# A change to a kernel

A Trainium2 kernel in Tile. Each change is traced through the code before it is run; then its result is given, and at the end why.

## The inputs

From the reference program:

~~~python
D_MODEL = 1024
BATCH = 1
SEQ = 256
DEPTH = 2
ATT_HEAD_DIM = 64
ATT_HEADS = D_MODEL // ATT_HEAD_DIM
ATT_WIDTH = ATT_HEADS * ATT_HEAD_DIM
ROT_DIM = ATT_HEAD_DIM // 4
ROPE_THETA = 500000.0
MOBA_BLOCK = 256
MOBA_TOPK = 3
MOBA_Q_CHUNK = 16
SSM_EXPAND = 2
D_INNER = SSM_EXPAND * D_MODEL
SSM_HEAD_DIM = 64
SSM_HEADS = D_INNER // SSM_HEAD_DIM
SSM_GROUPS = 8
SSM_STATE = 128
SSM_CONV = 4
SSM_CHUNK = 256
XBC_DIM = D_INNER + 2 * SSM_GROUPS * SSM_STATE
D_FF = 4 * D_MODEL
ALPHA = (2 * DEPTH) ** 0.25
BETA = (8 * DEPTH) ** -0.25
LN_EPS = 1e-5
RMS_EPS = 1e-5
IN_SPLITS = (ATT_WIDTH, ATT_WIDTH, ATT_WIDTH, D_INNER, XBC_DIM, SSM_HEADS, D_MODEL, D_MODEL)
IN_WIDTH = sum(IN_SPLITS)
kernel_name = 'moba_ssd_gated_hybrid_deepnorm'
_drawn_inputs = setup_inputs
def setup_inputs(seed: int = 0) -> dict:
    key = jax.random.key(seed)
    ks = jax.random.split(key, 20)
    f32 = jnp.float32
    def nrm(k, shape, scale):
        return jax.random.normal(k, shape, f32) * scale
    x = jax.random.normal(ks[0], (BATCH, SEQ, D_MODEL), f32)
    start = jax.random.randint(ks[1], (BATCH, 1), 0, 1024)
    positions = (start + jnp.arange(SEQ)[None, :]).astype(jnp.int32)
    ln1_g = 1.0 + nrm(ks[2], (DEPTH, D_MODEL), 0.02)
    ln1_b = nrm(ks[3], (DEPTH, D_MODEL), 0.02)
    w_in = nrm(ks[4], (DEPTH, D_MODEL, IN_WIDTH), D_MODEL ** -0.5)
    conv_w = nrm(ks[5], (DEPTH, SSM_CONV, XBC_DIM), SSM_CONV ** -0.5)
    conv_b = nrm(ks[6], (DEPTH, XBC_DIM), 0.01)
    u = jax.random.uniform(ks[7], (DEPTH, SSM_HEADS), f32)
    dt0 = jnp.exp(u * (math.log(0.1) - math.log(0.001)) + math.log(0.001))
    dt_bias = dt0 + jnp.log(-jnp.expm1(-dt0))
    a_log = jnp.log(jax.random.uniform(ks[8], (DEPTH, SSM_HEADS), f32, 1.0, 16.0))
    d_skip = 1.0 + nrm(ks[9], (DEPTH, SSM_HEADS), 0.1)
    ssm_norm_w = 1.0 + nrm(ks[10], (DEPTH, D_INNER), 0.02)
    w_attn_proj = nrm(ks[11], (DEPTH, ATT_WIDTH, D_MODEL), BETA * ATT_WIDTH ** -0.5)
    w_ssm_proj = nrm(ks[12], (DEPTH, D_INNER, D_MODEL), BETA * D_INNER ** -0.5)
    w_out = nrm(ks[13], (DEPTH, D_MODEL, D_MODEL), BETA * D_MODEL ** -0.5)
    ln2_g = 1.0 + nrm(ks[14], (DEPTH, D_MODEL), 0.02)
    ln2_b = nrm(ks[15], (DEPTH, D_MODEL), 0.02)
    w_up = nrm(ks[16], (DEPTH, D_MODEL, D_FF), D_MODEL ** -0.5)
    w_down = nrm(ks[17], (DEPTH, D_FF, D_MODEL), BETA * D_FF ** -0.5)
    return {'x': x, 'positions': positions, 'ln1_g': ln1_g, 'ln1_b': ln1_b, 'w_in': w_in,
            'conv_w': conv_w, 'conv_b': conv_b, 'dt_bias': dt_bias, 'a_log': a_log,
            'd_skip': d_skip, 'ssm_norm_w': ssm_norm_w, 'w_attn_proj': w_attn_proj,
            'w_ssm_proj': w_ssm_proj, 'w_out': w_out, 'ln2_g': ln2_g, 'ln2_b': ln2_b,
            'w_up': w_up, 'w_down': w_down}
def setup_inputs(seed=0):
    import zlib
    import numpy as np
    out = dict(_drawn_inputs(seed))
    spreads = {}
    factors = {'conv_b': 8.0, 'd_skip': 5.714, 'ssm_norm_w': 22.735, 'w_attn_proj': 3.102}
    for name, (base, spread) in spreads.items():
        noise = np.random.default_rng([zlib.crc32(name.encode()), seed]).standard_normal(out[name].shape)
        drawn = base * np.exp(spread * noise) if base else spread * noise
        out[name] = __import__('jax').numpy.asarray(drawn.astype(out[name].dtype))
    for name, factor in factors.items():
        out[name] = (out[name] * factor).astype(out[name].dtype)
    return out
~~~

## The kernel

This version passes the check below. Parts that the changes do not touch are left out, as marked.

~~~python
import math
from collections import defaultdict
from contextlib import ExitStack
import numpy as np
import concourse.bass as bass
import concourse.tile as tile
from concourse import mybir
from concourse._compat import with_exitstack
F32 = mybir.dt.float32
F32R = mybir.dt.float32r
I32 = mybir.dt.int32
AF = mybir.ActivationFunctionType
OP = mybir.AluOpType
D = 1024
S = 256
DEPTH = 2
ALPHA = float(np.float32((2 * DEPTH) ** 0.25))
EPS = 1e-5
NEG = -1.0e30
KD = D // 128
CHUNK = 512
NP = 32 * 5 + 16 + 16
HALVES = 185
HALF = 1024
KF = 32
SLOTS = 370
LATE = 79
U_BUFS = 31
Y_BUFS = 4
LOAD_AHEAD = 8
LOW_AHEAD = 4
START = -10
WARM = 10
SS0, SS_STRIDE = 72, 6.75
SS_AT = tuple(int(SS0 + SS_STRIDE * (2 * g + 1)) + 6 for g in range(8))
AT_S = (98, 111, 118, 125, 132, 138, 145, 152)
AT_V = (111, 125, 132, 138, 145, 152, 159, 165)
def _bcast_rows(ap, offset, n):
    return bass.AP(tensor=ap.tensor, offset=ap.offset + offset, ap=[[0, 128], [1, n]])
def _two_pi_pieces(n, bits):
    rest = 2.0 * math.pi
    out = []
    for _ in range(n):
        if rest == 0.0:
            break
        e = math.floor(math.log2(abs(rest)))
        q = 2.0 ** (e - bits + 1)
        p = round(rest / q) * q
        out.append(p)
        rest -= p
    return out
@with_exitstack
def trunk(ctx: ExitStack, tc: tile.TileContext, x, xT, pos, w, pch, hp, lnp, out):
    nc = tc.nc
    PSUM = bass.MemoryType.PSUM
    consts = ctx.enter_context(tc.tile_pool(name="consts", bufs=1))
    sb = ctx.enter_context(tc.tile_pool(name="sb", bufs=1))
    ps = ctx.enter_context(tc.tile_pool(name="ps", bufs=1, space=PSUM))
    dram = ctx.enter_context(tc.tile_pool(name="dram", bufs=1, space=bass.MemoryType.DRAM))
    ctx.enter_context(tc.manual_schedule())
    slots = {}
# ... lines 62 to 65 left out
    W = {}
    def at(s, fn, *a, **k):
        steps[int(s)].append(lambda: fn(*a, **k))
    busy = set()
    def res(s):
        s = int(s)
        while s in busy:
            s += 1
        busy.add(s)
        return s
    def u_tile(name, dt=F32, shape=(128, 2, CHUNK)):
        return sb.tile(list(shape), dt, name=name, tag="u", bufs=U_BUFS)
    def new_acc(name):
        return ps.tile([128, CHUNK], F32, name=name, tag="acc", bufs=4)
    def new_yav(name):
        return ps.tile([128, CHUNK], F32, name=name, tag="yav", bufs=2)
    def new_tmp(name):
        return ps.tile([128, CHUNK], F32, name=name, tag="tmp", bufs=2)
    raws = {}
    HALVED = ((0, 0), (0, 1), (0, 2))
    def pieces(key, only=None):
        if key not in HALVED:
            return (slice(0, HALF),)
        both = (slice(0, 512), slice(512, HALF))
        return both if only is None else both[only:only + 1]
    def load_half(key, only=None):
        L, h = key
        if key not in raws:
            raws[key] = u_tile(f"raw{L}_{h}", shape=(128, HALF))
        for c in (slice(0, HALF),) if only is None else pieces(key, only):
            nc.sync.dma_start(out=raws[key][:, c], in_=w[L * HALVES + h, :, c])
    def high_half(key, only=None):
        L, h = key
        if key not in W:
            W[key] = u_tile(f"whi{L}_{h}", F32R, (128, HALF))
        for c in pieces(key, only):
            nc.scalar.copy(out=W[key][:, c], in_=raws[key][:, c])
    def low_half(key):
        L, h = key
        lo = u_tile(f"wlo{L}_{h}", F32R, (128, HALF))
        raw = raws.pop(key)
        for c in pieces(key):
            nc.vector.tensor_tensor(out=lo[:, c], in0=raw[:, c], in1=W[key][:, c].bitcast(F32), op=OP.subtract)
        W[key] = (W[key], lo)
    def need(L, h, s, early=None):
        low = s - LOW_AHEAD if early is None else early
        lows[low].append((L, h))
        highs[low - 2].append((L, h))
        loads[low - 2 - LOAD_AHEAD].append((L, h))
    def mm3(o, xh, xl, wh, wl, first, last):
        nc.tensor.matmul(o, xh, wh, start=first, stop=False)
        nc.tensor.matmul(o, xh, wl, start=False, stop=False)
        nc.tensor.matmul(o, xl, wh, start=False, stop=last)
    def cols(base, L, h0, src, alloc, nk=KD, outer_from=None, quiet=False):
        g = {}
        outer_from = nk if outer_from is None else outer_from
        def slot(pairs):
            if "o" not in g:
                g["o"] = alloc()
            for low in range(2):
                for t, k in pairs:
                    wt, c = W[L, h0 + k // 2][low], (k % 2) * CHUNK
                    xh, xl, kk = src(k)
                    for j, x in enumerate((xh, xl)[:2 - low]):
                        nc.tensor.matmul(g["o"][t], x[:, kk, t * 128:t * 128 + 128], wt[:, c:c + CHUNK],
                                         start=(k == 0 and not low and not j), stop=(k == nk - 1 and low == 1))
        s = base
        for k in range(0, outer_from):
            if k % 2 == 0:
                need(L, h0 + k // 2, s)
            slots[s] = (slot, [(0, k), (1, k)])
            s += 1
        for t in range(2):
            for k in range(outer_from, nk, 2):
                if t == 0:
                    need(L, h0 + k // 2, s, base - 12 + k if quiet else None)
                slots[s] = (slot, [(t, k), (t, k + 1)])
                s += 1
        return g
    def acc_pair(name):
        def f():
            f.tile = [new_acc(name + "a"), new_acc(name + "b")]
            return f.tile
        return f
    def yav_pair(name):
        def f():
            f.tile = [new_yav(name + "a"), new_yav(name + "b")]
            return f.tile
        return f
    def rows(base, L, h0, k0, accs, src, outer=False):
        def one(t, n, k):
            wh, wl = W[L, h0 + k - k0]
            xh, xl, kk = src(k)
            mm3(accs()[n, t], xh[:, kk, t * 128:t * 128 + 128], xl[:, kk, t * 128:t * 128 + 128],
                wh[:, n * CHUNK:n * CHUNK + CHUNK], wl[:, n * CHUNK:n * CHUNK + CHUNK], k == 0, k == KF - 1)
        def slot(todo):
            for a in todo:
                one(*a)
# ... lines 164 to 177 left out
    ident = consts.tile([128, 128], F32, name="ident")
# ... lines 179 to 181 left out
    cmask = consts.tile([128, 384], F32, name="cmask")
    amask = consts.tile([128, 256], F32, name="amask")
    mhalf = consts.tile([128, 8], F32, name="mhalf")
    ones = consts.tile([128, 128], F32R, name="ones")
    def late_consts():
        nc.gpsimd.memset(cmask, 1.0)
        nc.gpsimd.memset(amask, 0.0)
        for c in (0, 256):
            nc.gpsimd.affine_select(out=cmask[:, c:c + 128], in_=cmask[:, c:c + 128], pattern=[[1, 128]],
                                    compare_op=OP.is_ge, fill=0.0, base=0, channel_multiplier=-1)
        nc.gpsimd.affine_select(out=amask[:, 128:256], in_=amask[:, 128:256], pattern=[[-1, 128]],
                                compare_op=OP.is_ge, fill=NEG, base=0, channel_multiplier=1)
        nc.gpsimd.memset(mhalf, -0.5)
        nc.vector.tensor_scalar(out=ones, in0=ident, scalar1=0.0, scalar2=1.0, op0=OP.mult, op1=OP.add)
# ... lines 196 to 199 left out
    x_tok = consts.tile([128, 2, D], F32, name="x_tok")
    def new_x(name):
        both = sb.tile([128, KD, 2, S], F32R, name=name, tag="xhl", bufs=1)
        return both[:, :, 0, :], both[:, :, 1, :], both
    X = {}
    X[0] = new_x("x0")
    xraw = {}
    def load_x(j):
        a, n = ((0, 1), (1, 1), (2, 2), (4, 2), (6, 2))[j]
        t = u_tile(f"xraw{j}", shape=(128, n, S))
        nc.sync.dma_start(out=t, in_=xT[:, a:a + n, :])
        xraw[a] = t
    def split_x(k, n):
        src = xraw[k]
        hi, lo = (X[0][i][:, k:k + n, :] for i in range(2))
        nc.scalar.copy(out=hi, in_=src)
        nc.vector.tensor_tensor(out=lo, in0=src, in1=hi.bitcast(F32), op=OP.subtract)
    def load_x_tok():
        nc.sync.dma_start(out=x_tok, in_=x.rearrange("(t p) d -> p t d", p=128))
    cos2 = consts.tile([128, 2, 16], F32, name="cos2")
    sin2 = consts.tile([128, 2, 16], F32, name="sin2")
    R = {}
    def rope_load():
        R["posi"] = consts.tile([128, 2], I32, name="posi")
        nc.gpsimd.dma_start(out=R["posi"], in_=pos)
        R["invf"] = consts.tile([128, 8], F32, name="invf")
        for j in range(8):
            nc.gpsimd.memset(R["invf"][:, j:j + 1], float(np.float32(500000.0 ** (-2.0 * j / 16.0))))
        for n in ("ang", "nrev"):
            R[n] = consts.tile([128, 2, 8], F32, name=n)
    def rope_angles():
        posf = consts.tile([128, 2], F32, name="posf")
        ang, nrev, MAGIC = R["ang"], R["nrev"], 12582912.0
        nc.vector.tensor_copy(posf, R["posi"])
        for t in range(2):
            nc.vector.tensor_scalar(out=ang[:, t, :], in0=R["invf"], scalar1=posf[:, t:t + 1], scalar2=None,
                                    op0=OP.mult)
        nc.vector.tensor_scalar(out=nrev, in0=ang, scalar1=1.0 / (2.0 * math.pi), scalar2=MAGIC,
                                op0=OP.mult, op1=OP.add)
        nc.vector.tensor_scalar(out=nrev, in0=nrev, scalar1=MAGIC, scalar2=None, op0=OP.subtract)
    def rope_reduce(a, b):
        ang, nrev = R["ang"], R["nrev"]
        for p in _two_pi_pieces(8, 6)[a:b]:
            nc.vector.scalar_tensor_tensor(out=ang, in0=nrev, scalar=-p, in1=ang, op0=OP.mult, op1=OP.add)
    def rope_sin():
        ang = R["ang"]
        nc.vector.tensor_scalar(out=ang, in0=ang, scalar1=3.1415925, scalar2=-3.1415925, op0=OP.min, op1=OP.max)
        nc.scalar.activation(sin2[:, :, 8:16], ang, AF.Sin)
    def rope_cos():
        ang, nrev = R["ang"], R["nrev"]
        nc.vector.tensor_scalar(out=sin2[:, :, 0:8], in0=sin2[:, :, 8:16], scalar1=-1.0, scalar2=None, op0=OP.mult)
        nc.vector.scalar_tensor_tensor(out=nrev, in0=ang, scalar=-1.0, in1=ang, op0=OP.mult, op1=OP.min)
        nc.vector.tensor_scalar(out=nrev, in0=nrev, scalar1=math.pi / 2, scalar2=None, op0=OP.add)
        for h in range(2):
            nc.scalar.activation(cos2[:, :, 8 * h:8 * h + 8], nrev, AF.Sin)
    def split_psum(s, hi, lo, src):
        nc.scalar.copy(out=hi, in_=src)
        if s is None:
            nc.vector.tensor_tensor(out=lo, in0=src, in1=hi.bitcast(F32), op=OP.subtract)
            return
        at(s, lambda: nc.vector.tensor_tensor(out=lo, in0=src, in1=hi.bitcast(F32), op=OP.subtract))
    def new_T(name):
        return (u_tile(name + "h", F32R, (128, 4, S)), u_tile(name + "l", F32R, (128, 4, S)))
    def transpose_half(s, dst, src, t, j, name):
        tp = new_tmp(name).rearrange("p (k s) -> p k s", k=4)
        for k in range(4):
            nc.tensor.transpose(tp[:, k, :], src[:, k * 128:k * 128 + 128], ident)
        split_psum(s, dst[0][:, j:j + 4, t * 128:t * 128 + 128], dst[1][:, j:j + 4, t * 128:t * 128 + 128], tp)
    def transpose_pair(src, c, name):
        tp = new_tmp(name).rearrange("p (k s) -> p k s", k=2)
        for k in range(2):
            for t in range(2):
                nc.tensor.transpose(tp[:, k, t * 128:t * 128 + 128],
                                    src[:, t, c + k * 128:c + k * 128 + 128], ident)
        return tp
    def rstd_of(dst, src, n):
        nc.gpsimd.tensor_tensor(out=dst, in0=src, in1=mhalf[:, 0:n], op=OP.pow)
    class Norm:
        def __init__(self, name, mix, gb, xn):
            self.name, self.mix, self.gb, self.xn = name, mix, gb, xn
            self.st, self.mv = {}, {}
        def part(self, t, n, bn=True):
            if n == 0:
                self.st[t] = sb.tile([128, 2, 6], F32, name=f"{self.name}st{t}", tag="st", bufs=3)
                self.mv[t] = sb.tile([128, 5], F32, name=f"{self.name}mv{t}", tag="mv", bufs=3)
            xs = x_tok[:, t, n * CHUNK:n * CHUNK + CHUNK]
            nc.vector.scalar_tensor_tensor(out=xs, in0=xs, scalar=ALPHA, in1=self.mix(n, t),
                                           op0=OP.mult, op1=OP.add)
            if bn:
                self.bn(t, n)
        def bn(self, t, n):
            nc.vector.bn_stats(out=self.st[t][:, n, :], in_=x_tok[:, t, n * CHUNK:n * CHUNK + CHUNK])
        def stats(self, t):
            mv = self.mv[t]
            nc.vector.bn_aggr(out=mv[:, 0:2], in_=self.st[t])
            nc.vector.tensor_scalar(out=mv[:, 2:3], in0=mv[:, 1:2], scalar1=EPS, scalar2=None, op0=OP.add)
            rstd_of(mv[:, 3:4], mv[:, 2:3], 1)
        def scale(self, t, ns=(0, 1)):
            mv, gb = self.mv[t], self.gb()
            for n in ns:
                xs = x_tok[:, t, n * CHUNK:n * CHUNK + CHUNK]
                nc.vector.scalar_tensor_tensor(out=xs, in0=xs, scalar=mv[:, 0:1], in1=gb[n][:, 0, :],
                                               op0=OP.subtract, op1=OP.mult)
                nc.vector.scalar_tensor_tensor(out=xs, in0=xs, scalar=mv[:, 3:4], in1=gb[n][:, 1, :],
                                               op0=OP.mult, op1=OP.add)
        def scale_aside(self, t, n):
            mv, gb = self.mv[t], self.gb()
            xs = x_tok[:, t, n * CHUNK:n * CHUNK + CHUNK]
            nc.vector.scalar_tensor_tensor(out=mv[:, 4:5], in0=mv[:, 0:1], scalar=-1.0, in1=mv[:, 3:4],
                                           op0=OP.mult, op1=OP.mult)
            nc.scalar.activation(xs, xs, AF.Identity, scale=mv[:, 3:4], bias=mv[:, 4:5])
            nc.gpsimd.tensor_tensor(out=xs, in0=xs, in1=gb[n][:, 0, :], op=OP.mult)
            nc.gpsimd.tensor_tensor(out=xs, in0=xs, in1=gb[n][:, 1, :], op=OP.add)
            nc.sync.dma_start(out=out[t * 128:t * 128 + 128, n * CHUNK:n * CHUNK + CHUNK], in_=xs)
        def centre(self, t, n):
            xs = x_tok[:, t, n * CHUNK:n * CHUNK + CHUNK]
            nc.vector.scalar_tensor_tensor(out=xs, in0=xs, scalar=self.mv[t][:, 0:1], in1=self.gb()[n][:, 0, :],
                                           op0=OP.subtract, op1=OP.mult)
        def last(self, t, n, eng):
            xs = x_tok[:, t, n * CHUNK:n * CHUNK + CHUNK]
            nc.vector.scalar_tensor_tensor(out=xs, in0=xs, scalar=self.mv[t][:, 3:4], in1=self.gb()[n][:, 1, :],
                                           op0=OP.mult, op1=OP.add)
            eng.dma_start(out=out[t * 128:t * 128 + 128, n * CHUNK:n * CHUNK + CHUNK], in_=xs)
        def turn(self, t, n):
            transpose_half(None, X[self.xn], x_tok[:, t, n * CHUNK:n * CHUNK + CHUNK], t, 4 * n,
                           f"{self.name}x{t}{n}")
    def load_ln(dst, L, which):
        for n in range(2):
            g = u_tile(f"ln{L}{which}{n}")
            for j in range(2):
                nc.gpsimd.dma_start(out=g[:, j, :], in_=_bcast_rows(
                    lnp, ((L * 2 + which) * 2 + j) * D + n * CHUNK, CHUNK))
            dst.append(g)
    def plan_layer(L):
        B = L * SLOTS
        P = {}
        def load_params():
            P["pc"] = sb.tile([128, NP], F32, name=f"pc{L}", tag="pc", bufs=2)
            nc.gpsimd.dma_start(out=P["pc"], in_=pch[L])
            P["hp"] = sb.tile([128, 2, 32], F32, name=f"hpt{L}", tag="hpt", bufs=2)
            nc.gpsimd.dma_start(out=P["hp"], in_=bass.AP(tensor=hp.tensor, offset=hp.offset + L * 64,
                                                         ap=[[0, 128], [32, 2], [1, 32]]))
        at(B - 40 if L else 1, load_params)
        busy.update(B + v + i for v in AT_S for i in range(2))
        xsrc = lambda k: (X[2 * L][0], X[2 * L][1], k)
        def gemm_ct(o, h, half):
            wh, wl = W[L, h]
            for i in range(4):
                k, c = 4 * half + i, (4 * half + i) * 128
                xh, xl, kk = xsrc(k)
                a, b = wh[:, c:c + 128], wl[:, c:c + 128]
                nc.tensor.matmul(o, a, xh[:, kk, :], start=(k == 0), stop=False)
                nc.tensor.matmul(o, a, xl[:, kk, :], start=False, stop=False)
                nc.tensor.matmul(o, b, xh[:, kk, :], start=False, stop=(k == KD - 1))
        def gemm_ct2(o, h, half, src, k0=None, nh=1):
            wh, wl = W[L, h]
            k0 = 4 * half if k0 is None else k0
            end = k0 + 4 == 8 * nh
            def both():
                for i in range(4):
                    x2, kk = src(k0 + i)
                    nc.tensor.matmul(o, wh[:, (4 * half + i) * 128:(4 * half + i) * 128 + 128],
                                     x2[:, kk].rearrange("p j s -> p (j s)"), start=(k0 + i == 0),
                                     stop=(end and i == 3))
            def left():
                for i in range(4):
                    x2, kk = src(k0 + i)
                    nc.tensor.matmul(o[:, 0:S], wl[:, (4 * half + i) * 128:(4 * half + i) * 128 + 128],
                                     x2[:, kk, 0, :], start=False, stop=False)
            for f in (left, both) if k0 % 8 == 4 else (both, left):
                f()
        def take_right(out, o):
            nc.scalar.copy(out=out, in_=o[:, S:2 * S])
        def add_left(out, o):
            nc.vector.tensor_tensor(out=out, in0=o[:, 0:S], in1=out, op=OP.add)
        def dt_slot(half):
            if half == 0:
                P["dtp"] = new_acc(f"dtp{L}")
            gemm_ct(P["dtp"][:, 0:S], 4, half)
        def dt_evac():
            P["dtc"] = sb.tile([32, S], F32, name=f"dtc{L}", tag="csT", bufs=2)
            nc.scalar.copy(out=P["dtc"], in_=P["dtp"][0:32, 0:S])
        def dt_tok():
            dtp = new_tmp(f"dtt{L}")
            for t in range(2):
                nc.tensor.transpose(dtp[:, t * 32:t * 32 + 32], P["dtc"][:, t * 128:t * 128 + 128],
                                    ident[0:32, 0:32])
            P["dtp"] = dtp
        def dt_softplus():
            hpt, dtp = P["hp"], P["dtp"]
            aneg = sb.tile([128, 32], F32, name=f"aneg{L}", tag="aneg", bufs=1)
            dt = sb.tile([128, 2, 32], F32, name=f"dt{L}", tag="dt", bufs=2)
            dw = sb.tile([128, 4, 64], F32, name=f"dw{L}", tag="dw", bufs=1)
# ... lines 393 to 411 left out
            adt = sb.tile([128, 2, 32], F32, name=f"adt{L}", tag="adt", bufs=1)
            P["adt"] = adt
            nc.vector.tensor_tensor(out=adt, in0=dt, in1=aneg.unsqueeze(1).to_broadcast([128, 2, 32]), op=OP.mult)
        def dt_sums():
            adt = P["adt"]
            csp = new_tmp(f"csp{L}")
            nc.tensor.matmul(csp[0:32, 0:256], adt[:, 0, :], cmask[:, 0:256], start=True, stop=False)
            nc.tensor.matmul(csp[0:32, 128:256], adt[:, 1, :], cmask[:, 0:128], start=False, stop=True)
            csT = sb.tile([32, S], F32, name=f"csT{L}", tag="csT", bufs=2)
            nc.scalar.copy(out=csT, in_=csp[0:32, 0:256])
            P["csT"] = csT
            P["csd"] = dram.tile([32, S], F32, name=f"csd{L}", tag="csd", bufs=2)
            nc.sync.dma_start(out=P["csd"], in_=csT)
        def dt_turn():
            ctp = new_tmp(f"ctp{L}")
            for t in range(2):
                nc.tensor.transpose(ctp[:, t * 32:t * 32 + 32], P["csT"][:, t * 128:t * 128 + 128],
                                    ident[0:32, 0:32])
            cst = sb.tile([128, 2, 32], F32, name=f"cst{L}", tag="cst", bufs=2)
            nc.vector.tensor_copy(cst.rearrange("p t h -> p (t h)"), ctp[:, 0:64])
            P["cst"] = cst
        need(L, 4, B + 8)
        for half in range(2):
            slots[B + 8 + half] = (dt_slot, half)
        at(B + 10, dt_evac)
        at(B + 12, dt_tok)
        at(B + 12, dt_softplus)
        at(B + 17, dt_sums)
        at(B + 27, dt_turn)
        busy.update(B + i for i in (12, 17, 27))
        XB = B + 10
        cacc, c4s = {}, {}
        def conv_slot(i, half):
            if half == 0:
                cacc[i] = new_acc(f"acc_x{L}_{i}")
            gemm_ct(cacc[i][:, 0:S], 5 + i, half)
        def conv_taps(i, first):
            if i % 4 == 0 and first:
                c4s[i // 4] = u_tile(f"cv{L}_{i // 4}", shape=(128, 4, S))
            pc, c, o = P["pc"], c4s[i // 4][:, i % 4, :], cacc[i][:, 0:S]
            q = i * 5
            if first:
                nc.scalar.activation(c, o, AF.Identity, scale=pc[:, q + 3:q + 4], bias=pc[:, q + 4:q + 5])
                return
            for j in range(3):
                d = 3 - j
                nc.vector.scalar_tensor_tensor(out=c[:, d:S], in0=o[:, 0:S - d], scalar=pc[:, q + j:q + j + 1],
                                               in1=c[:, d:S], op0=OP.mult, op1=OP.add)
        def conv_silu(b):
            nc.scalar.activation(c4s[b], c4s[b], AF.Silu)
        xs_t, cbm = {}, {}
        def xs_turn(b, t):
            if t == 0:
                xs_t[b] = u_tile(f"xs{L}{b}")
            tp = new_tmp(f"xtp{L}{b}{t}")
            for i in range(4):
                nc.tensor.transpose(tp[:, i * 128:i * 128 + 128], c4s[b][:, i, t * 128:t * 128 + 128], ident)
            nc.scalar.copy(out=xs_t[b][:, t, :], in_=tp)
        def xs_dt(b, t):
            x = xs_t[b][:, t, :].rearrange("p (h d) -> p h d", h=8)
            nc.gpsimd.tensor_tensor(out=x, in0=x, in1=P["dt"][:, t, 8 * b:8 * b + 8].unsqueeze(2).to_broadcast(
                [128, 8, 64]), op=OP.mult)
        def cb_make(g):
            c4 = c4s[4 + g // 2]
            bt, ct = c4[:, 2 * (g % 2), :], c4[:, 2 * (g % 2) + 1, :]
            cp = new_tmp(f"cbp{L}{g}")
            nc.tensor.matmul(cp[:, 0:256], bt[:, 0:128], ct, start=True, stop=True)
            nc.tensor.matmul(cp[:, 256:384], bt[:, 128:256], ct[:, 128:256], start=True, stop=True)
            cbm[g] = sb.tile([128, 384], F32, name=f"cb{L}{g}", tag="cb", bufs=8)
            nc.vector.tensor_tensor(out=cbm[g], in0=cp[:, 0:384], in1=cmask, op=OP.mult)
        for i in range(32):
            need(L, 5 + i, XB + 2 * i)
            for half in range(2):
                slots[XB + 2 * i + half] = (conv_slot, i, half)
            at(XB + 2 * i + 2, conv_taps, i, True)
            at(XB + 2 * i + 3, conv_taps, i, False)
        for b in range(8):
            r = XB + 8 * b + 8
            at(r + 2, conv_silu, b)
            for j in range(2):
                if b < 4:
                    e = res(r + 7 + j)
                    at(e, xs_turn, b, j)
                    at(e, xs_dt, b, j)
                else:
                    at(res(r + 5 + j), cb_make, 2 * (b - 4) + j)
        T = {}
        def qk_evac(which, c, f):
            tk = T[which + "s", c] = u_tile(f"{which}s{L}{c}")
            for t in range(2):
                nc.scalar.copy(out=tk[:, t, :], in_=f.tile[t])
        def qk_rope(which, c):
            tk = T[which + "s", c]
            rt = sb.tile([128, 2, 8, 16], F32, name=f"{which}r{L}{c}", tag="rope", bufs=1)
            t4 = tk.rearrange("p t (h d) -> p t h d", h=8)
            for o in range(2):
                nc.vector.tensor_tensor(
                    out=rt[:, :, :, 8 * o:8 * o + 8], in0=t4[:, :, :, 8 - 8 * o:16 - 8 * o],
                    in1=sin2[:, :, 8 * o:8 * o + 8].unsqueeze(2).to_broadcast([128, 2, 8, 8]), op=OP.mult)
            a = t4[:, :, :, 0:16]
            nc.vector.tensor_tensor(out=a, in0=a, in1=cos2.unsqueeze(2).to_broadcast([128, 2, 8, 16]), op=OP.mult)
            nc.vector.tensor_tensor(out=a, in0=a, in1=rt, op=OP.add)
        def qk_turn(which, c, j):
            if j == 0:
                T[which, c] = u_tile(f"{which}T{L}{c}", shape=(128, 4, S))
            tp = transpose_pair(T[which + "s", c], 256 * j, f"{which}tp{L}{c}{j}")
            eng = nc.scalar.copy if j == 0 else nc.vector.tensor_copy
            eng(out=T[which, c][:, 2 * j:2 * j + 2, :], in_=tp)
        def v_evac(c, f):
            T["v", c] = u_tile(f"v{L}{c}")
            for t in range(2):
                nc.scalar.copy(out=T["v", c][:, t, :], in_=f.tile[t])
        for c in range(2):
            for i, which in enumerate("qkv"):
# ... lines 526 to 528 left out
                cols(base, L, 37 + 4 * (j - 1) if j else 0, xsrc, f,
                     outer_from=0 if (j == 0 and L) else None, quiet=True)
                if which == "v":
                    at(base + 8, v_evac, c, f)
                else:
                    late = LATE if (j == 0 and not L) else 0
                    at(base + 9, qk_evac, which, c, f)
                    at(base + 9 + late, qk_rope, which, c)
                    at(res(base + 12 + late), qk_turn, which, c, 0)
                    at(res(base + 13 + late), qk_turn, which, c, 1)
        zs, ga, gs = {}, {}, {}
        zb = {}
        def z_slot(i, half):
            if half == 0:
                zb[i] = new_acc(f"acc_z{L}_{i}")
            gemm_ct2(zb[i], 57 + i, half, lambda k: (X[2 * L][2], k))
        def z_right(i):
            if i % 4 == 0:
                zs[i // 4] = u_tile(f"z{L}{i // 4}", shape=(128, 4, S))
            take_right(zs[i // 4][:, i % 4, :], zb[i])
        def z_left(i):
            add_left(zs[i // 4][:, i % 4, :], zb.pop(i))
        def z_silu(b):
            nc.scalar.activation(zs[b], zs[b], AF.Silu)
        for i in range(16):
            base = B + 114 + 2 * i
            need(L, 57 + i, base)
            for half in range(2):
                slots[base + half] = (z_slot, i, half)
            at(base + 2, z_right, i)
            at(base + 3, z_left, i)
            if i % 4 == 3:
                at(base + 4, z_silu, i // 4)
        def gate_evac(d, n, f, name):
            d[n] = u_tile(f"{name}{L}{n}")
            for t in range(2):
                nc.scalar.activation(d[n][:, t, :], f.tile[t], AF.Sigmoid)
        for d, name, base, h0 in ((ga, "ga", B + 146, 73), (gs, "gs", B + 162, 81)):
            for n in range(2):
                f = acc_pair(f"acc_{name}{L}{n}")
                cols(base + 8 * n, L, h0 + 4 * n, xsrc, f)
                at(base + 8 * n + 8, gate_evac, d, n, f, name)
        G = {}
        attT = {}
        def at_scores(p):
            sp = [new_tmp(f"sp{L}_{2 * p + i}") for i in range(2)]
            c, kk = p // 4, p % 4
            for a, b in ((0, 128), (128, 384)):
                for i in range(2):
                    qh, kh = T["q", c][64 * i:64 * i + 64, kk, :], T["k", c][64 * i:64 * i + 64, kk, :]
                    nc.tensor.matmul(sp[i][:, a:b], qh[:, a:a + 128], kh[:, 0:b - a], start=True, stop=True)
            for i in range(2):
                at_mask(2 * p + i, sp[i])
        def at_mask(h, sp):
            e = sb.tile([128, 384], F32, name=f"pe{L}_{h}", tag="e15", bufs=4)
            nm = sb.tile([128, 6], F32, name=f"nm{L}_{h}", tag="nm", bufs=3)
            for t, (a, b) in enumerate(((0, 128), (128, 384))):
                nc.vector.tensor_tensor_reduce(out=e[:, a:b], in0=sp[:, a:b], in1=amask[:, 256 + a - b:256], scale=-0.125,
                                               scalar=3.0e38, op0=OP.add, op1=OP.min, accum_out=nm[:, t:t + 1])
            G["e", h], G["nm", h] = e, nm
        def at_exp(h):
            e, nm = G["e", h], G["nm", h]
            for t, (a, b) in enumerate(((0, 128), (128, 384))):
                nc.scalar.activation(e[:, a:b], e[:, a:b], AF.Exp, scale=-1.0, bias=nm[:, t:t + 1],
                                     accum_out=nm[:, 2 + t:3 + t])
        def at_norm(h):
            e, nm = G["e", h], G.pop(("nm", h))
            nc.vector.reciprocal(out=nm[:, 4:6], in_=nm[:, 2:4])
            for t, (a, b) in enumerate(((0, 128), (128, 384))):
                nc.vector.tensor_scalar(out=e[:, a:b], in0=e[:, a:b], scalar1=nm[:, 4 + t:5 + t], scalar2=None,
                                        op0=OP.mult)
        def at_turn(h):
            e = G.pop(("e", h))
            tp = new_tmp(f"pt{L}_{h}")
            for i in range(3):
                nc.tensor.transpose(tp[:, i * 128:i * 128 + 128], e[:, i * 128:i * 128 + 128], ident)
            pt = sb.tile([128, 384], F32, name=f"pts{L}_{h}", tag="pt", bufs=2)
            nc.scalar.copy(out=pt, in_=tp[:, 0:384])
            G["pt", h] = pt
# ... lines 608 to 620 left out
        def at_out(s, g):
            if g % 2 == 0:
                attT[g // 2] = new_T(f"attT{L}{g // 2}")
            r = slice(2 * (g % 2), 2 * (g % 2) + 2)
            split_psum(s, attT[g // 2][0][:, r, :], attT[g // 2][1][:, r, :], G.pop(("av", g)))
        def at_pair(p):
            s = B + AT_S[p]
            at(s, at_scores, p)
            for i in range(2):
                at(s + 1 + i, at_exp, 2 * p + i)
                at(s + 2 + i, at_norm, 2 * p + i)
            v = B + AT_V[p]
            r = v - 5
            for i in range(2):
                r = res(r)
                at(r, at_turn, 2 * p + i)
                r += 1
            assert r < v
            at(v, at_av, p)
            if p % 2 == 1:
                at(v + 1, at_out, v + 1, p // 2)
        E = {}
        yT = {}
        def ss_load(p):
            E["pb", p] = sb.tile([128, 2, S], F32, name=f"pb{L}_{p}", tag="pb", bufs=2)
            nc.sync.dma_start(out=E["pb", p].rearrange("p i s -> p (i s)"),
                              in_=P["csd"][2 * p:2 * p + 2, :].rearrange("h s -> (h s)").partition_broadcast(128))
        def ss_seg(p):
            pb = E.pop(("pb", p))
            e = sb.tile([128, 2, 384], F32, name=f"ev{L}_{p}", tag="e3", bufs=3)
            cst = P["cst"]
            for i in range(2):
                h = 2 * p + i
                for t in range(2):
                    nc.vector.tensor_scalar(out=e[:, i, 256 * t:256 + 128 * t], in0=pb[:, i, 128 * t:256],
                                            scalar1=cst[:, t, h:h + 1], scalar2=0.0,
                                            op0=OP.subtract, op1=OP.min)
            E[p] = e
        def ss_exp(p):
            nc.scalar.activation(E[p], E[p], AF.Exp)
        def ss_mask(p):
            e = E[p]
            nc.vector.tensor_tensor(out=e, in0=e, in1=cbm[p // 2].unsqueeze(1).to_broadcast([128, 2, 384]),
                                    op=OP.mult)
        def ss_y(p):
            g = p // 2
            if p % 2 == 0:
                E["yp", g] = new_yav(f"yp{L}{g}").rearrange("p (k s) -> p k s", k=2)
            yp, e, xt = E["yp", g][:, p % 2, :], E.pop(p), xs_t[p // 4]
            for t in range(2):
                for i in range(2):
                    hs = slice((2 * (p % 4) + i) * 64, (2 * (p % 4) + i) * 64 + 64)
                    nc.tensor.matmul(yp[64 * i:64 * i + 64, 128 * t:256], xt[:, t, hs],
                                     e[:, i, 256 * t:256 + 128 * t], start=(t == 0), stop=(t == 1))
        def ss_sum(g):
            y = sb.tile([128, 2, S], F32, name=f"y{L}{g}", tag="y", bufs=Y_BUFS)
            yp = E.pop(("yp", g))
            for k in range(2):
                ct = 2 * g + k
                nc.vector.scalar_tensor_tensor(out=y[:, k, :], in0=c4s[ct // 4][:, ct % 4, :],
                                               scalar=P["pc"][:, 176 + ct:177 + ct], in1=yp[:, k, :],
                                               op0=OP.mult, op1=OP.add)
            E["y", g] = y
        def ss_gate(g):
            y = E["y", g]
            k = 2 * (g % 2)
            nc.vector.tensor_tensor(out=y, in0=y, in1=zs[g // 2][:, k:k + 2, :], op=OP.mult)
        def ss_square(g):
            E["sq", g] = sb.tile([128, 2, S], F32, name=f"sq{L}{g}", tag="sq", bufs=1)
            nc.scalar.activation(E["sq", g], E["y", g], AF.Square)
        def ss_add(g):
            sq = E["sq", g]
            nc.vector.tensor_tensor(out=sq[:, 0, :], in0=sq[:, 0, :], in1=sq[:, 1, :], op=OP.add)
        def ss_sq_high(g):
            E["sh", g] = sb.tile([128, 2, S], F32R, name=f"sh{L}{g}", tag="sh", bufs=1)
            nc.scalar.copy(out=E["sh", g][:, 0, :], in_=E["sq", g][:, 0, :])
        def ss_sq_low(g):
            sh = E["sh", g]
            nc.vector.tensor_tensor(out=sh[:, 1, :], in0=E.pop(("sq", g))[:, 0, :], in1=sh[:, 0, :].bitcast(F32),
                                    op=OP.subtract)
        def ss_mean(g):
            tp = new_tmp(f"sqp{L}{g}")
            sh = E.pop(("sh", g))
            for j in range(2):
                nc.tensor.matmul(tp[:, 0:S], ones, sh[:, j, :], start=(j == 0), stop=(j == 1))
            r = sb.tile([128, S], F32, name=f"rs{L}{g}", tag="rs", bufs=1)
            rc = sb.tile([128, 8], F32, name=f"rc{L}{g}", tag="rc", bufs=2)
            nc.vector.transpose(r, tp[:, 0:S])
            nc.vector.tensor_scalar(out=rc, in0=r.rearrange("p (b r) -> p b r", b=8)[:, :, 0],
                                    scalar1=1.0 / 256.0, scalar2=EPS, op0=OP.mult, op1=OP.add)
            rstd_of(rc, rc, 8)
            E["rs", g], E["rc", g] = r, rc
        def ss_rstd(g):
            nc.vector.transpose(E["rs", g].rearrange("p (b r) -> p b r", b=8),
                                E.pop(("rc", g)).unsqueeze(2).to_broadcast([128, 8, 32]))
        def ss_scale(g):
            y, r = E["y", g], E.pop(("rs", g))
            for k in range(2):
                ct = 2 * g + k
                nc.vector.scalar_tensor_tensor(out=y[:, k, :], in0=y[:, k, :],
                                               scalar=P["pc"][:, 160 + ct:161 + ct], in1=r,
                                               op0=OP.mult, op1=OP.mult)
        def ss_high(g):
            if g % 2 == 0:
                yT[g // 2] = new_T(f"yT{L}{g // 2}")
            k = 2 * (g % 2)
            nc.scalar.copy(out=yT[g // 2][0][:, k:k + 2, :], in_=E["y", g])
        def ss_low(g):
            k = 2 * (g % 2)
            hi, lo = (a[:, k:k + 2, :] for a in yT[g // 2])
            nc.vector.tensor_tensor(out=lo, in0=E.pop(("y", g)), in1=hi.bitcast(F32), op=OP.subtract)
        free = 0
        for g in range(8):
            v = B + SS_AT[g]
            for p in (2 * g, 2 * g + 1):
                s = int(B + SS0 + SS_STRIDE * p)
                at(s - 10, ss_load, p)
                at(s - 1, ss_seg, p)
                at(s + 2, ss_exp, p)
                at(s + 3, ss_mask, p)
                at(v, ss_y, p)
            at(v + 1, ss_sum, g)
            s = free = max(v + 2, B + 114 + 8 * (g // 2) + 12, free + 7)
            for i, step in ((-1, ss_gate), (1, ss_square), (2, ss_add), (3, ss_sq_high), (5, ss_sq_low)):
                at(s + i, step, g)
            s = res(s + 8)
            at(s, ss_mean, g)
            at(s + 2, ss_rstd, g)
            at(s + 2, ss_scale, g)
            at(s + 3, ss_high, g)
            at(s + 5, ss_low, g)
        for p in range(8):
            at_pair(p)
        mT, mb = {}, {}
        gb1, gb2 = [], []
        def ap_gate(n, f):
            for t in range(2):
                a = ga[n][:, t, :]
                nc.vector.tensor_tensor(out=a, in0=f.tile[t], in1=a, op=OP.mult)
        def merge(n, t, f):
            m = gs[n][:, t, :]
            nc.vector.tensor_tensor(out=m, in0=f.tile[t], in1=m, op=OP.mult)
            nc.vector.tensor_tensor(out=m, in0=m, in1=ga[n][:, t, :], op=OP.add)
        def merge_turn(n, t):
            if t == 0:
                mT[n] = new_T(f"mT{L}{n}")
            transpose_half(None, mT[n], gs[n][:, t, :], t, 0, f"mTt{L}{n}{t}")
        for n in range(2):
            f = acc_pair(f"acc_ap{L}{n}")
            cols(B + 178 + 8 * n, L, 89 + 4 * n, lambda k: (*attT[k // 4], k % 4), f)
            at(B + 178 + 8 * n + 8, ap_gate, n, f)
        for n in range(2):
# ... lines 773 to 788 left out
        def new_x_at(i):
            X[i] = new_x(f"x{i}")
# ... lines 791 to 803 left out
        M = B + 242
        hT, hr = {}, {}
        msrc = lambda k: (X[2 * L + 1][0], X[2 * L + 1][1], k)
        def up_relu(c, t, o):
            if t == 0:
                hr[c] = u_tile(f"rl{L}{c}")
            nc.scalar.activation(hr[c][:, t, :], o, AF.Relu)
        def up_square(c, t):
            r = hr[c][:, t, :]
            nc.vector.tensor_tensor(out=r, in0=r, in1=r, op=OP.mult)
        def up_turn(s, t):
            if t == 0:
                hT[0] = new_T(f"hT{L}0")
            transpose_half(s, hT[0], hr[0][:, t, :], t, 0, f"hTt{L}{t}")
# ... lines 818 to 823 left out
        ub = {}
        def up_slot(c, i, half):
            if half == 0:
                ub[c, i] = (new_tmp if i % 2 else new_yav)(f"up{L}{c}{i}")
            gemm_ct2(ub[c, i], 125 + 8 * (c - 1) + i, half, lambda k: (X[2 * L + 1][2], k))
        def up_part(c, i):
            return hr[c][:, i // 2, (i % 2) * S:(i % 2) * S + S]
        def up_right(c, i):
            if i == 0:
                hr[c] = u_tile(f"rl{L}{c}")
            take_right(up_part(c, i), ub[c, i])
        def up_left(c, i):
            add_left(up_part(c, i), ub.pop((c, i)))
        def up_relu_square(c, j):
            r = hr[c][:, j, :]
            nc.vector.scalar_tensor_tensor(out=r, in0=r, scalar=0.0, in1=r, op0=OP.max, op1=OP.mult)
        def up_high(c, j):
            if j == 0:
                hT[c] = new_T(f"hT{L}{c}")
            nc.scalar.copy(out=hT[c][0][:, 2 * j:2 * j + 2, :], in_=hr[c][:, j, :].rearrange("p (k s) -> p k s", k=2))
        def up_low(c, j):
            nc.vector.tensor_tensor(out=hT[c][1][:, 2 * j:2 * j + 2, :],
                                    in0=hr[c][:, j, :].rearrange("p (k s) -> p k s", k=2),
                                    in1=hT[c][0][:, 2 * j:2 * j + 2, :].bitcast(F32), op=OP.subtract)
# ... lines 848 to 862 left out
        def dacc():
            if not D2:
                for n in range(2):
                    for t in range(2):
                        D2[n, t] = new_acc(f"acc_d{L}{n}{t}")
            return D2
# ... lines 869 to 880 left out
        if last:
# ... lines 882 to 889 left out
            for n in range(2):
                at(e + 4, nm2.last, 1, n, (nc.sync, nc.scalar)[n])
            return
        at(e, nm2.scale, 0)
        at(e + 2, nm2.part, 1, 0, False)
        at(e + 3, nm2.turn, 0, 0)
        at(e + 3, nm2.bn, 1, 0)
        at(e + 4, nm2.part, 1, 1)
        at(e + 4, nm2.turn, 0, 1)
        at(e + 4, nm2.stats, 1)
        at(e + 4, nm2.scale, 1)
        at(e + 7, nm2.turn, 1, 0)
        at(e + 8, nm2.turn, 1, 1)
        busy.update(e + i for i in (3, 4, 7, 8))
    at(3, late_consts)
    at(2, rope_load)
    at(74, rope_angles)
    at(76, rope_reduce, 0, 4)
    at(77, rope_reduce, 4, 8)
    at(78, rope_sin)
    at(79, rope_cos)
    at(150, load_x_tok)
    for L in range(DEPTH):
        plan_layer(L)
    def pull(d, first):
        for s in sorted(s for s in d if s < first):
            d[first] += d.pop(s)
        d[first].sort()
    for d, first in ((loads, START + 1), (highs, -3), (lows, -3)):
        pull(d, first)
# ... lines 920 to 942 left out
        for key in highs.get(s, ()):
            high_half(key)
        for key in lows.get(s, ()):
# ... lines 946 to 948 left out
        for key in loads.get(s, ()):
# ... lines 950 to 953 left out
def _cols(m, c0, n):
    kb = m.shape[0] // 256
    a = m[:, c0:c0 + n * CHUNK].reshape(kb, 2, 128, n, CHUNK)
    return a.transpose(3, 0, 2, 1, 4).reshape(n * kb, 128, HALF)
def _rows(m):
    return m.reshape(-1, 128, D)
def _tiles(m, starts):
    out = [m[:, a:a + 128].reshape(-1, KD, 128, 128).transpose(0, 2, 1, 3).reshape(-1, 128, HALF) for a in starts]
    return np.concatenate(out)
def _layout(inputs):
    f = {k: np.asarray(v) for k, v in inputs.items()}
    halves, pch, hp, lnp = [], [], [], []
    X = 5120
# ... lines 967 to 969 left out
    for L in range(DEPTH):
# ... lines 971 to 1005 left out
def kernel(**inputs):
# ... lines 1007 to 1010 left out
    for name, a in _layout(inputs).items():
        a = np.ascontiguousarray(a)
        arrays[f"in_{name}_dram"] = a
        args.append(nc.dram_tensor(f"in_{name}_dram", a.shape, mybir.dt.from_np(a.dtype), kind="ExternalInput").ap())
    args.append(nc.dram_tensor("out_0_dram", (S, D), F32, kind="ExternalOutput").ap())
# ... lines 1016 to 1020 left out
~~~

## The check

Each version is built for the chip and then run in the instruction-level simulator with its race detector on. The run must end, and the outputs must be finite and agree with the reference within bounds. A version can fail by a data race, a semaphore race, a deadlock, NaN or inf, wrong values, a read of memory that it has not written, or a refusal by the build. The simulator fills memory that was never written with NaN and refuses most reads of bytes that still belong to an earlier tile. Tile gives a tile its slot at its first write; tiles of one tag take their slots in the order in which the code first writes them, while other ready work may be reordered; a deadlock over slots is found when the kernel is built. The race detector takes semaphore waits and drains, with what follows from them, as order. Queue order serves between TensorE's matmuls and transposes, except in the row-tile case below; on another engine it does not order a compute instruction's write after an earlier compute instruction's read, whatever the distance. It also counts as data races, when nothing orders them, two engines on one PSUM bank and 32-partition quadrant, reads included; two matmuls from different row tiles of one tiling mode into one bank and quadrant; and two Pool instructions in which different Q7 cores both read or both write the same 16 partitions, the cores being counted from each operand's start partition. A wait on an engine's compute instruction covers its earlier compute instructions. Most reads of SBUF or PSUM bytes last written under another tensor's name are refused, padding included.

## Change 1, to the kernel above

~~~diff
--- before.py
+++ after.py
@@ -33,6 +33,7 @@
 WARM = 10
 SS0, SS_STRIDE = 72, 6.75
 SS_AT = tuple(int(SS0 + SS_STRIDE * (2 * g + 1)) + 6 for g in range(8))
+GATES = 180
 AT_S = (98, 111, 118, 125, 132, 138, 145, 152)
 AT_V = (111, 125, 132, 138, 145, 152, 159, 165)
 def _bcast_rows(ap, offset, n):
@@ -88,6 +89,8 @@
             return (slice(0, HALF),)
         both = (slice(0, 512), slice(512, HALF))
         return both if only is None else both[only:only + 1]
+    def aside(h):
+        return (5 <= h < 37 or 57 <= h < 73) and h % 2
     def load_half(key, only=None):
         L, h = key
         if key not in raws:
@@ -105,7 +108,8 @@
         lo = u_tile(f"wlo{L}_{h}", F32R, (128, HALF))
         raw = raws.pop(key)
         for c in pieces(key):
-            nc.vector.tensor_tensor(out=lo[:, c], in0=raw[:, c], in1=W[key][:, c].bitcast(F32), op=OP.subtract)
+            eng = nc.gpsimd if aside(h) else nc.vector
+            eng.tensor_tensor(out=lo[:, c], in0=raw[:, c], in1=W[key][:, c].bitcast(F32), op=OP.subtract)
         W[key] = (W[key], lo)
     def need(L, h, s, early=None):
         low = s - LOW_AHEAD if early is None else early
@@ -370,8 +374,8 @@
                 f()
         def take_right(out, o):
             nc.scalar.copy(out=out, in_=o[:, S:2 * S])
-        def add_left(out, o):
-            nc.vector.tensor_tensor(out=out, in0=o[:, 0:S], in1=out, op=OP.add)
+        def add_left(out, o, to=None):
+            nc.vector.tensor_tensor(out=out if to is None else to, in0=o[:, 0:S], in1=out, op=OP.add)
         def dt_slot(half):
             if half == 0:
                 P["dtp"] = new_acc(f"dtp{L}")
@@ -434,17 +438,24 @@
         for half in range(2):
             slots[B + 8 + half] = (dt_slot, half)
         at(B + 10, dt_evac)
-        at(B + 12, dt_tok)
-        at(B + 12, dt_softplus)
-        at(B + 17, dt_sums)
-        at(B + 27, dt_turn)
-        busy.update(B + i for i in (12, 17, 27))
+        at(B + 13, dt_tok)
+        at(B + 13, dt_softplus)
+        at(B + 21, dt_sums)
+        at(B + 36, dt_turn)
+        busy.update(B + i for i in (13, 21, 36))
         XB = B + 10
         cacc, c4s = {}, {}
         def conv_slot(i, half):
             if half == 0:
-                cacc[i] = new_acc(f"acc_x{L}_{i}")
-            gemm_ct(cacc[i][:, 0:S], 5 + i, half)
+                cacc[i] = (new_yav if i % 3 == 2 else new_acc)(f"acc_x{L}_{i}")
+            gemm_ct2(cacc[i], 5 + i, half, lambda k: (X[2 * L][2], k))
+        rights = {}
+        def conv_right(i):
+            if i % 2 == 0:
+                rights[i // 2] = sb.tile([128, 2, S], F32, name=f"xr{L}_{i // 2}", tag="y", bufs=Y_BUFS)
+            take_right(rights[i // 2][:, i % 2, :], cacc[i])
+        def conv_left(i):
+            add_left(rights[i // 2][:, i % 2, :], cacc[i], cacc[i][:, 0:S])
         def conv_taps(i, first):
             if i % 4 == 0 and first:
                 c4s[i // 4] = u_tile(f"cv{L}_{i // 4}", shape=(128, 4, S))
@@ -483,18 +494,20 @@
             need(L, 5 + i, XB + 2 * i)
             for half in range(2):
                 slots[XB + 2 * i + half] = (conv_slot, i, half)
-            at(XB + 2 * i + 2, conv_taps, i, True)
-            at(XB + 2 * i + 3, conv_taps, i, False)
+            at(XB + 2 * i + 2, conv_right, i)
+            at(XB + 2 * i + 2, conv_left, i)
+            at(XB + 2 * i + 4, conv_taps, i, True)
+            at(XB + 2 * i + 5, conv_taps, i, False)
         for b in range(8):
             r = XB + 8 * b + 8
-            at(r + 2, conv_silu, b)
+            at(r + 5, conv_silu, b)
             for j in range(2):
                 if b < 4:
-                    e = res(r + 7 + j)
+                    e = res(r + 12 + j)
                     at(e, xs_turn, b, j)
                     at(e, xs_dt, b, j)
                 else:
-                    at(res(r + 5 + j), cb_make, 2 * (b - 4) + j)
+                    at(res(r + 12 + j), cb_make, 2 * (b - 4) + j)
         T = {}
         def qk_evac(which, c, f):
             tk = T[which + "s", c] = u_tile(f"{which}s{L}{c}")
@@ -562,12 +575,15 @@
         def gate_evac(d, n, f, name):
             d[n] = u_tile(f"{name}{L}{n}")
             for t in range(2):
-                nc.scalar.activation(d[n][:, t, :], f.tile[t], AF.Sigmoid)
+                nc.scalar.copy(out=d[n][:, t, :], in_=f.tile[t])
+        def gate_sigmoid(d, n):
+            nc.scalar.activation(d[n], d[n], AF.Sigmoid)
         for d, name, base, h0 in ((ga, "ga", B + 146, 73), (gs, "gs", B + 162, 81)):
             for n in range(2):
                 f = acc_pair(f"acc_{name}{L}{n}")
                 cols(base + 8 * n, L, h0 + 4 * n, xsrc, f)
                 at(base + 8 * n + 8, gate_evac, d, n, f, name)
+                at(B + GATES + n, gate_sigmoid, d, n)
         G = {}
         attT = {}
         def at_scores(p):
@@ -634,7 +650,7 @@
             for i in range(2):
                 r = res(r)
                 at(r, at_turn, 2 * p + i)
-                r += 1
+                r += 1 + p // 7
             assert r < v
             at(v, at_av, p)
             if p % 2 == 1:
@@ -743,12 +759,12 @@
             s = free = max(v + 2, B + 114 + 8 * (g // 2) + 12, free + 7)
             for i, step in ((-1, ss_gate), (1, ss_square), (2, ss_add), (3, ss_sq_high), (5, ss_sq_low)):
                 at(s + i, step, g)
-            s = res(s + 8)
+            s = res(s + 9)
             at(s, ss_mean, g)
-            at(s + 2, ss_rstd, g)
-            at(s + 2, ss_scale, g)
-            at(s + 3, ss_high, g)
-            at(s + 5, ss_low, g)
+            at(s + 3, ss_rstd, g)
+            at(s + 3, ss_scale, g)
+            at(s + 4, ss_high, g)
+            at(s + 6, ss_low, g)
         for p in range(8):
             at_pair(p)
         mT, mb = {}, {}
@@ -903,11 +919,11 @@
         busy.update(e + i for i in (3, 4, 7, 8))
     at(3, late_consts)
     at(2, rope_load)
-    at(74, rope_angles)
-    at(76, rope_reduce, 0, 4)
-    at(77, rope_reduce, 4, 8)
-    at(78, rope_sin)
-    at(79, rope_cos)
+    at(7, rope_angles)
+    at(8, rope_reduce, 0, 4)
+    at(9, rope_reduce, 4, 8)
+    at(10, rope_sin)
+    at(11, rope_cos)
     at(150, load_x_tok)
     for L in range(DEPTH):
         plan_layer(L)
~~~

### Trace

1. Hunks in the diff's order.
 - `GATES = 180`: a new step number.
 - `aside(h)` and `low_half`: odd conv and z halves (5..36, 57..72) compute their low part on `nc.gpsimd`, into tag "u".
 - `add_left(..., to)`: the destination may differ from `out`.
 - dt: steps 12/12/17/27 become 13/13/21/36, and `busy` follows.
 - `conv_slot`: `gemm_ct2` over all 512 columns, with every third tile in tag "yav".
 - `conv_right`/`conv_left`: an SBUF tile [128,2,256] in tag "y" (bufs `Y_BUFS` = 4), with the sum written to PSUM.
 - Taps move two steps later, `conv_silu` three, `xs_turn` five, `cb_make` seven.
 - Gates: a copy first, then an in-place Sigmoid at B+180+n.
 - `at_turn`: pair 7 has a gap of 2.
 - ss: the mean goes from `res(s + 8)` to `res(s + 9)`, and its followers from +2,+2,+3,+5 to +3,+3,+4,+6.
 - Rope: steps 74..79 become 7..11.

2. Low halves on Pool. The operands are `raw[:, c]`, `W[key][:, c].bitcast(F32)` and `lo[:, c]`, all in SBUF. The Trainium skill's PSUM page bars Pool only from PSUM. `h` is bound by `L, h = key`. Each Q7 core reads and writes its own 16 partitions, so nothing crosses cores. Legal.

3. Conv matmuls. For half 0, k0=0 gives `both` then `left`: the first matmul has start=True over columns 0..511, and `left` then accumulates on 0..255. For half 1, k0=4 gives `left` then `both`, with stop at i=3. A tile is 512 fp32, exactly one 2 KiB bank, so start clears only that tile's bits. The left half holds wh·xh + wl·xh and the right half wh·xl, the same three products as `gemm_ct`. The weight slices `(4 * half + i) * 128` match those of `gemm_ct`, so the layout is unchanged.

4. `conv_left` has in0 = PSUM left half, in1 = SBUF right part, out = the PSUM left half in place, F32. That is one PSUM input and a 4-byte write, which the PSUM page permits. `conv_right` of the same i writes `rights[i // 2][:, i % 2, :]` just before, in the same step. For i=0: matmuls at B+10 and B+11, right/left at B+12, taps at B+14 and B+15. For i=31: matmuls at B+72 and B+73, right/left at B+74, taps at B+78 and B+79. Each read follows its write.

5. Are acc and yav slots free in time? The i%3==2 tiles take "yav" (2 bufs): i=8 reuses the slot of i=2, whose taps end at XB+9, against a first write at XB+16. For acc (4 bufs), i=6 reuses the slot of i=0: taps end at XB+5, first write at XB+12. The last yav conv is i=29, freed at B+73, before `ss_y` at B+84. The q0 pair's tag lies in the unprinted lines 526-528; its evacuation is at B+9.

6. Conv's consumers. `conv_silu(b)` is at XB+8b+13 against last taps at XB+8b+11. `xs_turn(3)` is from B+54, before `ss_y` at B+84. `cb_make(0)` is near B+62, before `ss_mask(0)` at B+75; `cb_make(7)` is near B+87, before B+172. All are ordered.

7. The dt chain: sums and the `csd` write at B+21, turn at B+36; the readers are `ss_load` at B+62 and `ss_seg` at B+71. `xs_dt` comes after B+13. Tag "csT" has two bufs for two tiles per layer. Rope: `rope_load` at 2, angles at 7, cos at 11, first use at B+83 or later. Gates: the last evacuation is at B+178, Sigmoid at B+180/181, `ap_gate` at B+186.

8. at_turn for p=7: v=165, r=160. Step 160 is free, then 162, and 162 < 165 satisfies the assert. For p=3: r=133 is busy (132,133), so 134, then 135 is taken by the new mean, so 136 < 138. The assert holds.

9. Tag "y" in the conv phase. `rights` tiles are allocated every four steps and freed after the odd `conv_left`, the last at B+74. `ss_sum(0)` is at B+85, so they do not overlap with the ss tiles.

10. Tag "y" in the ss phase, where the release moved. `SS_AT` = 84, 98, 111, 125, 138, 152, 165, 179, so `ss_sum` first writes y at B+85, 99, 112, 126, 139, 153, 166, 180. `free` for g=0 is max(86, 126, 7) = 126; then 133, 140, 147, 154, 161, 168, 181.

11. Old timing for g=0: `res(134)`. Taken by AT_S are 132,133 and 138,139, so 134 is free and `ss_low(0)` sits at B+139. That is the step of `ss_sum(4)`, but `at` was called for g=0 first, so `ss_low(0)` stands earlier in that step's list. Four bufs just suffice.

12. New timing for g=0: `res(135)` = 135. Then `ss_rstd` and `ss_scale` at 138, `ss_high(0)` at 139, `ss_low(0)` at 135+6 = 141. `ss_low(0)` holds the last read of y 0, `in0=E.pop(("y", g))`. y 0, 1, 2 and 3 fill all four slots by B+126. `ss_sum(4)` at B+139 needs a fifth, which becomes free only after an instruction the code issues at B+141.

13. Can anything lift `ss_low(0)` over it? Both are on `nc.vector`, and `ctx.enter_context(tc.manual_schedule())` is in force with steps emitted in number order, which suggests the written order is kept. The vector queue is strict FIFO by the Trainium skill's TensorE page. `ss_sum(4)` would then wait for a release standing behind it in its own queue: a cycle. No hunk changes `Y_BUFS = 4`.

14. The other groups: y 5 is written at 153 while `ss_low(1)` is at res(142)+6 = 148. y 6 is at 166, against `ss_low(2)` at 149+6 = 155. y 7 is at 180, against 156+6 = 162. Only g=4 against g=0 crosses, in layer 0 first. Tag "rs" (1 buf): mean 135, scale 138, next mean 142, no crossing.

15. "u" slots: B/C `cv` tiles live about five steps longer and `xs` tiles start five later. Around B+86 a rough count is 25 of 31, so no shortage is indicated there.

16. Weighing: the arithmetic and operands hold. The fault met first is the fifth "y" tile, requested two steps before the oldest is freed, and the build should find this slot deadlock. The remaining doubt is whether the manual schedule might still move `ss_low(0)` ahead. The forecast is a deadlock.

Verdict before the run: it deadlocks (chance of passing: 10 in 100).

### Result

The version deadlocked.

~~~text
DeadlockException: Deadlock detected!
Tile y04_2575 (needed by I-2576, InstTensorScalarPtr from kernel.py::696) is waiting for a slot of tag 'y' of pool 'sb' (bufs=4); all of that tag's slots are held by y00_1549, y01_1775, y02_1994, y03_2268.
Tile sqp01_2646 (needed by I-2647, InstMatmult from kernel.py::721) is waiting for a slot of tag 'tmp' of pool 'ps' (bufs=2); all of that tag's slots are held by pt0_8_2597, pt0_9_2624.
If the tiles on a line above must be live at the same time, raise bufs= for their tag or give some of them another tag.
  line 1032, in kernel: with tile.TileContext(nc) as tc:
~~~

## Trying a fix

Step 12 found it: y04_2575 is `ss_sum(4)`'s tile at 139, and y00_1549 is held until `ss_low(0)` at 141. Tag 'tmp' (sqp01_2646) likely only follows. The repair must put `ss_low(0)` ahead of `ss_sum(4)`; a fifth 2 KiB buffer would strain SBUF.

~~~diff
--- before.py
+++ after.py
@@ -765,5 +765,5 @@
             at(s + 3, ss_scale, g)
             at(s + 4, ss_high, g)
-            at(s + 6, ss_low, g)
+            at(s + 4, ss_low, g)
         for p in range(8):
             at_pair(p)
~~~

With the mean kept at 135, `ss_high(0)` and then `ss_low(0)` come at 139, both entered before `ss_sum(4)`, so the oldest of four y tiles is released first. No space is added, and every low part returns to its old offset, 9 + 4 = 8 + 5. The vector queue now waits on the copy of the same step, which depends only on earlier work. The remaining risk is a hidden 'u' or 'tmp' crossing. Chance of passing: 77 in 100.

The patched version passed the check.

The run confirms the cure, though not on a chip: `ss_low(0)` is listed ahead of `ss_sum(4)` at 139 and the build no longer deadlocks. The 'tmp' line went too, so it was a consequence, as guessed. Whether a fifth y buffer would fit was not tested. The patch gives up two steps of distance between `ss_high` and `ss_low` in every group; the later mean and the rest of the change stay.

## Why change 1 failed

The rule is the check's: tiles of one tag are first written in the order of the code, and with four slots held a fifth y tile needs the release of one of the four, here the first. The hand-made schedule has to list that release earlier. Before the change `ss_low(0)` stood at 134 + 5 = 139, in the same step as `ss_sum(4)`. Only its earlier place in that step's list protected the four slots.

On a chip. The build stops while the instructions are being ordered, so no program exists and nothing reaches a chip.

The trace in hindsight. Steps 10 to 12 decided it; recounted, they hold.

Three steps hold false numbers. Step 4: "taps at B+78 and B+79"; for i=31 they are at B+76 and B+77. Step 6: "before B+172"; the first mask of group 7 is `ss_mask(14)` at B+169. Step 8 compares 162 with 165 and 136 with 138; `r` is advanced once more before the assert, which tests 164 and 137 and still holds. None of these touches the finding.

Step 13 guessed that the manual schedule keeps the written order; the results bear this out. Step 5's evacuation at B+9 and step 7's "B+83 or later" rest on left-out lines, and step 15 is a rough count. The runs do not settle those numbers, but the patched version shows that they cause no failure there.

To carry over. When a change delays the last read of a tile in a hand-ordered schedule, or moves forward the first write of a later tile of its tag, compare for each tile the step of that read with the step at which the tile `bufs` later is first written, and look at list order when the steps are equal.
